# A change to a kernel

A Trainium2 kernel in raw Bass. Each change is traced through the code before it is run; then its result is given, and at the end why.

## The inputs

From the reference program:

~~~python
D_MODEL = 1024
BATCH = 1
SEQ = 512
DEPTH = 2
GRID_W = 64
CTX_LEN = 256
ROPE_THETA = 10000.0
RMS_EPS = 1e-6
GLA_HEADS = 4
GLA_DK = 64
GLA_DV = 128
GLA_RANK = 16
GLA_TAU = 16.0
GLA_CHUNK = 64
SWA_HEADS = 8
SWA_KV_HEADS = 2
SWA_HD = 64
WINDOW = 128
SWA_BLOCK = WINDOW
MLA_HEADS = 8
MLA_Q_RANK = 512
MLA_KV_RANK = 256
MLA_NOPE = 128
MLA_ROPE = 64
MLA_V = 128
MLA_BLOCK = 128
MLA_SCALE = (MLA_NOPE + MLA_ROPE) ** -0.5
N_EXPERTS = 64
TOP_K = 8
N_GROUPS = 8
TOPK_GROUPS = 4
D_EXPERT = 256
D_SHARED = 256
ROUTED_SCALE = 2.5
MOE_BLOCK = 128
EVEN_SPLITS = (GLA_HEADS * GLA_DK, GLA_HEADS * GLA_DK, GLA_HEADS * GLA_DV, GLA_HEADS * GLA_DV, GLA_RANK, GLA_RANK, SWA_HEADS * SWA_HD, SWA_KV_HEADS * SWA_HD, SWA_KV_HEADS * SWA_HD)
EVEN_IN = sum(EVEN_SPLITS)
EVEN_OUT = GLA_HEADS * GLA_DV + SWA_HEADS * SWA_HD
ODD_SPLITS = (MLA_Q_RANK, MLA_KV_RANK, MLA_ROPE)
ODD_IN = sum(ODD_SPLITS)
ODD_OUT = MLA_HEADS * MLA_V
N_EVEN = (DEPTH + 1) // 2
N_ODD = DEPTH // 2
~~~

The reference program's inputs, by name, type and shape:

~~~text
x: float32 [1, 512, 1024]
c: float32 [1, 1024]
ctx: float32 [1, 256, 1024]
c_ctx: float32 [1024]
w_mod: float32 [2, 1024, 6144]
b_mod: float32 [2, 6144]
g_mix_pre: float32 [2, 1024]
g_mix_post: float32 [2, 1024]
g_ffn_pre: float32 [2, 1024]
g_ffn_post: float32 [2, 1024]
w_in_e: float32 [1, 1024, 2336]
gla_wa2: float32 [1, 2, 16, 256]
gla_ba: float32 [1, 2, 256]
gla_norm: float32 [1, 128]
swa_sink: float32 [1, 8]
w_out_e: float32 [1, 1024, 1024]
w_in_o: float32 [1, 1024, 832]
mla_q_norm: float32 [1, 512]
mla_kv_norm: float32 [1, 256]
w_uq: float32 [1, 512, 1536]
w_ukv: float32 [1, 256, 2048]
w_out_o: float32 [1, 1024, 1024]
w_router: float32 [2, 1024, 64]
b_router: float32 [2, 64]
w_exp_gate: float32 [2, 64, 1024, 256]
w_exp_up: float32 [2, 64, 1024, 256]
w_exp_down: float32 [2, 64, 256, 1024]
w_sh_gate: float32 [2, 1024, 256]
w_sh_up: float32 [2, 1024, 256]
w_sh_down: float32 [2, 256, 1024]
~~~

## The kernel

This version passes the check below. Parts that the changes do not touch are left out, as marked.

~~~python
from contextlib import ExitStack
import numpy as np
import concourse.bass as bass
from concourse import mybir
F32 = mybir.dt.float32
I32 = mybir.dt.int32
ALU = mybir.AluOpType
ACT = mybir.ActivationFunctionType
AX = mybir.AxisListType.X
P = 128
D = 1024
KD = D // P
NCTX, NLAT = 256, 512
T = NCTX + NLAT
NT = T // P
CT = NCTX // P
# ... lines 17 to 19 left out
SH, SKV, SHD, WIN = 8, 2, 64, 128
# ... lines 21 to 39 left out
EXPERT_W = 2 * KD * DE + 2 * D
QUADS = 4
LOADED = 4
# ... lines 43 to 47 left out
class Phase:
# ... lines 49 to 58 left out
    def sb(self, name, shape, dt=F32):
        return self.stack.enter_context(self.nc.sbuf_tensor(self.tag + name, shape, dt))
    def ps(self, name, shape, dt=F32):
        return self.stack.enter_context(self.nc.psum_tensor(self.tag + name, shape, dt))
# ... lines 63 to 88 left out
def start(tr):
    nc, dr = tr.nc, tr.dram
    N = 2 * D // 512
    with Phase(nc) as ph:
# ... lines 93 to 103 left out
        with ph.block() as block:
            @block.sync
            def _(sp):
# ... lines 107 to 114 left out
                sp.dma_start(tr.ident[:], dr["c_ident"]).then_inc(h_loaded, 16)
# ... lines 116 to 121 left out
            def _(act):
# ... lines 123 to 132 left out
                nc.scalar.activation(rt[:], tr.h_ss[:], ACT.Sqrt, bias=tr.eps[:, 0:1], scale=1.0 / D).then_inc(rooted, 1)
# ... lines 134 to 166 left out
        self.tr, self.nc = tr, tr.nc
# ... lines 168 to 206 left out
def norm_transpose(tr, layer, uT, load_ahead):
    nc = tr.nc
    with Phase(nc) as ph:
        xn = [ph.sb(f"xn{i}", [P, D]) for i in range(2)]
        pt = [ph.ps(f"pt{i}", [P, 4, P]) for i in range(4)]
        scaled, turned, placed = ph.sem("scaled"), ph.sem("turned"), ph.sem("placed")
        placed_v = ph.sem("placed_v")
        with ph.block() as block:
# ... lines 215 to 218 left out
            def _(act):
                for t in range(NT):
                    s = 1 if t < CT else 0
                    act.wait_ge(turned, 2 * t + 2)
                    for k in range(4, 8):
                        nc.scalar.activation(uT[:, k, t * P:(t + 1) * P], pt[(2 * t + 1) % 4][:, k - 4, :],
                                             ACT.Identity, bias=tr.pre_shift[:, layer, k, s:s + 1],
                                             scale=tr.pre_scale[:, layer, k, s:s + 1]).then_inc(placed, 1)
            @block.vector
            def _(dve):
                def scale(t):
                    if t >= 2:
                        dve.wait_ge(turned, 2 * (t - 1))
                    nc.vector.tensor_scalar(xn[t % 2][:], tr.h[:, t, :], tr.h_rs[:, t:t + 1], None, ALU.mult) \
                        .then_inc(scaled, 1)
# ... lines 234 to 244 left out
            def _(pe):
                for t in range(NT):
                    pe.wait_ge(scaled, t + 1)
                    for half in range(2):
                        if t >= 2:
                            pe.wait_ge(placed if half else placed_v, 4 * (t - 1))
# ... lines 251 to 270 left out
def even_project(tr, uT, qkT, aT, sqT, skT, v, gs, sv, spare, decays, w, w_loaded):
# ... lines 272 to 285 left out
    MC, MBUF, ABUF = 256, 5, 4
    slices = [(0, n) for n in range(2 * D // MC, 6 * D // MC)] + [(1, n) for n in range(6 * D // MC)]
    items = [(i, s) for i, (layer, n) in enumerate(slices) for s in range(1 if layer and n >= 2 * D // MC else 2)]
# ... lines 289 to 294 left out
    with Phase(nc) as ph:
# ... lines 296 to 319 left out
        with ph.block() as block:
            @block.sync
            def _(sp):
# ... lines 323 to 327 left out
                for q in range(ROWS):
                    sp.wait_ge(stored[q], 16 * sum(m // 2 % ROWS == q for m in range(len(items))))
# ... lines 330 to 412 left out
ORDER = [list(range(NT)), list(range(CT))[::-1] + list(range(CT, NT))[::-1]]
# ... lines 414 to 481 left out
def gla_outputs(tr, spare, qa, qb, kb, v, sm, gs, cat):
    nc, dr = tr.nc, tr.dram
    with Phase(nc) as ph:
# ... lines 485 to 499 left out
        with ph.block() as block:
# ... lines 501 to 506 left out
            def _(pe):
# ... lines 508 to 516 left out
                def from_states(c):
                    if c >= 2:
                        pe.wait_ge(out_read, c - 1)
                    own = [d for d in range(2) if c != ORDER[d][0]]
                    for j in range(2):
                        for d in own:
                            x = 2 * d + j
                            mm = nc.tensor.matmul(op[c % 2][0][:, 2 * j:2 * j + 2, :], qa[:, x, c * P:(c + 1) * P],
                                                  sm[:, c, x, :, :], start=(d == own[0]), stop=(d == own[-1]))
# ... lines 526 to 582 left out
            def _(act):
# ... lines 584 to 588 left out
                nc.scalar.activation(rt[:], ss[:], ACT.Sqrt, bias=tr.eps[:, 0:1], scale=1.0 / GDV).then_inc(rooted, 1)
# ... lines 590 to 596 left out
def local_attention(tr, sqT, skT, sv, cat, qkT, aT, qa, kb, carry):
# ... lines 598 to 600 left out
    scale = float(SHD ** -0.5)
    rotating = [sqT[:, i, NCTX:T] for i in range(SH // 2)] + [skT[:, i, NCTX:T] for i in range(SKV)]
    def keys(t):
        if t < CT:
            return list(range(CT)), 0
        near = [j for j in (t - 1, t, t + 1) if CT <= j < NT]
        return list(range(CT)) + near, (1 if t == CT else 0)
    with Phase(nc) as ph:
        s = [ph.sb(f"s{i}", [P, SH, NK]) for i in range(2)]
        pT = ph.sb("pT", [P, CT + 3, SH, P])
# ... lines 611 to 622 left out
        reset = pT[:, CT + 2].rearrange("p h n -> p (h n)")[:, 0:T]
# ... lines 624 to 649 left out
        with ph.block() as block:
# ... lines 651 to 672 left out
            def _(pe):
                def score(t, head):
                    near = keys(t)[0][CT:]
# ... lines 676 to 681 left out
                    if t == CT and head == 0:
# ... lines 683 to 708 left out
                def turn_quad(n):
# ... lines 710 to 715 left out
                    for i in range(4):
                        mm = nc.tensor.transpose(turn[n % 2][:, i, :], s[t % 2][:, 4 * q + i, b * P:(b + 1) * P],
                                                 tr.ident[:])
# ... lines 719 to 731 left out
                def turn_back(t):
# ... lines 733 to 735 left out
                    for i in range(SH // SKV):
                        mm = nc.tensor.transpose(op[:, i, :, :].rearrange("p g e -> p (g e)"), oT[:, i, :], tr.ident[:])
# ... lines 738 to 755 left out
            def _(dve):
# ... lines 757 to 816 left out
                def decays_between(t, i):
                    if 1 <= t < CT + 1 and i in (2, 5):
# ... lines 819 to 828 left out
                def mask_scores(t, head):
                    nk = len(keys(t)[0]) * P
# ... lines 831 to 834 left out
                    nc.vector.tensor_tensor_reduce(s[t % 2][:, head, 0:nk], raw[n % 2][:, NCTX:NCTX + nk],
                                                   mask[:, keys(t)[1], 0:nk], 1.0, NEG, ALU.add, ALU.max,
                                                   top[:, t, head:head + 1]).then_inc(masked, 1)
                def maxima(t):
                    dve.wait_ge(masked, SH * (t + 1))
                    nc.vector.scalar_tensor_tensor(m[:, t, :], top[:, t, :], scale, sink[:], ALU.mult, ALU.max) \
# ... lines 841 to 883 left out
            def _(act):
                def exps(t):
                    nk = len(keys(t)[0]) * P
                    act.wait_ge(negated, t + 1)
                    for head in range(SH):
                        nc.scalar.activation(s[t % 2][:, head, 0:nk], s[t % 2][:, head, 0:nk], ACT.Exp,
                                             bias=nm[:, t, head:head + 1], scale=scale,
# ... lines 891 to 901 left out
                def log_decays():
                    for x in range(4):
                        act.wait_ge(absed, 2 * x + 2)
                        nc.scalar.activation(qa[:, x, :], qa[:, x, :], ACT.Exp, scale=-1.0).then_inc(exped, 1)
# ... lines 906 to 908 left out
                def factors(x):
                    act.wait_ge(relative, x + 2)
                    nc.scalar.activation(qa[:, x, :], kb[:, x, :], ACT.Exp, scale=1.0 / GTAU).then_inc(factor_q, 1)
                    act.wait_ge(factor_q, x + 1)
                    nc.scalar.activation(kb[:, x, :], kb[:, x, :], ACT.Exp, scale=-1.0 / GTAU).then_inc(factor_k, 1)
# ... lines 914 to 936 left out
                for d in range(2):
                    b = ORDER[d][0]
                    for lo, hi in ((0, b), (b + 1, NT)):
                        if lo < hi:
                            nc.scalar.activation(carry[:, d, lo:hi, :], carry[:, d, lo:hi, :], ACT.Exp, scale=1.0 / GTAU)
def even_mixer(tr, layer):
    nc = tr.nc
    with ExitStack() as st:
        def sb(name, shape):
            return st.enter_context(nc.sbuf_tensor(name, shape, F32))
        cat = sb("cat_e", [P, NT, D])
        with ExitStack() as st:
# ... lines 949 to 965 left out
            with ExitStack() as late:
# ... lines 967 to 973 left out
                mix_out(tr, layer, cat, tile_major(cat), list(range(NT)), w_out[:], out_loaded)
        feed_forward(tr, layer, cat, list(range(NT)))
def mod_vector(tr, layer, i, s):
    return tr.mod_row[layer, i, s:s + 1, :].to_broadcast([P, D])
def mix_out(tr, layer, cat, vT, tiles, w, w_loaded):
    nc = tr.nc
    n_t = len(tiles)
    kinds = [0, 1] if tiles[0] < CT else [0]
    with Phase(nc) as ph:
# ... lines 983 to 995 left out
        y_scaled, h_done, scaled, row_done = ph.sem("y_scaled"), ph.sem("h_done"), ph.sem("scaled"), ph.sem("row_done")
        row_stored = [ph.sem(f"row_stored{i}") for i in range(2)]
        v_turned, v_v, v_a = ph.sem("v_turned"), ph.sem("v_placed_v"), ph.sem("v_placed_a")
        with ph.block() as block:
            @block.sync
            def _(sp):
# ... lines 1002 to 1004 left out
                for n, t in enumerate(tiles):
# ... lines 1006 to 1010 left out
            def _(pe):
                def turn_cat(n):
                    for half in range(2):
                        if n:
                            pe.wait_ge(cat_a if half else cat_v, n)
                        for k in range(4):
                            mm = nc.tensor.transpose(cb[half][:, k, :], cat[:, tiles[n], half * 4 + k:D:KD], tr.ident[:])
                        mm.then_inc(cat_turned, 1)
                def turn_v(n):
                    pe.wait_ge(row_done, n + 1)
                    for half in range(2):
                        if n:
                            pe.wait_ge(v_a if half else v_v, n)
                        for k in range(4):
                            mm = nc.tensor.transpose(vb[half][:, k, :], row[n % 2][:, half * 4 + k:D:KD], tr.ident[:])
# ... lines 1026 to 1028 left out
                for n in range(n_t):
# ... lines 1030 to 1035 left out
                    for half in range(2):
                        for k in range(KD):
                            mm = nc.tensor.matmul(yb[n % 2][:, half * 512:(half + 1) * 512], cT[n % 2][:, k, :],
                                                  w[:, k, half * 512:(half + 1) * 512],
# ... lines 1040 to 1045 left out
            def _(act):
# ... lines 1047 to 1051 left out
                def root(n, which, src):
# ... lines 1053 to 1056 left out
                    nc.scalar.activation(rt[:, which, n:n + 1], ss[:, which, n:n + 1], ACT.Sqrt,
                                         bias=tr.eps[:, 0:1], scale=1.0 / D).then_inc(rooted, 1)
                def place_v(n):
                    act.wait_ge(v_turned, 2 * n + 2)
                    nc.scalar.copy(vT[:, tiles[n], 4:8, :], vb[1][:]).then_inc(v_a, 1)
                place_cat(0)
                for n, t in enumerate(tiles):
# ... lines 1064 to 1067 left out
                    act.wait_ge(h_done, n + 1)
# ... lines 1069 to 1073 left out
            def _(dve):
# ... lines 1075 to 1079 left out
                def place_v(n):
                    dve.wait_ge(v_turned, 2 * n + 1)
                    nc.vector.tensor_copy(vT[:, tiles[n], 0:4, :], vb[0][:]).then_inc(v_v, 1)
# ... lines 1083 to 1088 left out
                for n, t in enumerate(tiles):
                    s = 1 if t < CT else 0
# ... lines 1091 to 1098 left out
                    nc.vector.tensor_tensor(tr.h[:, t, :], tr.h[:, t, :], tmp[n % 2][:], ALU.add).then_inc(h_done, 1)
                    dve.wait_ge(h_done, n + 1)
                    invert(n, 1)
                    nc.vector.scalar_tensor_tensor(tmp[n % 2][:], tr.h[:, t, :], rs[:, 1, n:n + 1], mb[:, 1, s, :],
                                                   ALU.mult, ALU.mult).then_inc(scaled, 1)
# ... lines 1104 to 1107 left out
            def _(pool):
                pool.wait_ge(loaded, 16 * 3 * len(kinds))
                for n, t in enumerate(tiles):
                    s = 1 if t < CT else 0
                    pool.wait_ge(scaled, n + 1)
# ... lines 1113 to 1126 left out
def route(tr, layer, vT, picks, tiles, ring, xg, s_hT, s_sg, gu_landed, down_landed):
    nc, dr = tr.nc, tr.dram
    n_t = len(tiles)
    with Phase(nc) as ph:
        wr = ring[:, 0, 2048:2048 + KD * NE].rearrange("p (k e) -> p k e", k=KD)
        bias = ph.sb("bias", [P, NE])
        before, name = ph.sb("before", [P, P]), ph.sb("name", [P, NT, TOPK])
# ... lines 1134 to 1143 left out
        sel = ring[:, 0, 1024:1024 + n_t * NE].rearrange("p (n e) -> p n e", e=NE)
        chosen = ph.sb("chosen", [P, n_t + 1, NE])
        m8 = ring[:, 0, 512:512 + n_t * NG * 8].rearrange("p (n g x) -> p n g x", g=NG, x=8)
# ... lines 1147 to 1178 left out
        lT = ring[:, 0, 0:HALF * P].rearrange("p (n t) -> p n t", t=P)
        s_up = [ring[:, LOADED - 1, EXPERT_W - 512 * (i + 3):EXPERT_W - 512 * (i + 2)] for i in range(2)]
# ... lines 1181 to 1200 left out
        with ph.block() as block:
            @block.sync
            def _(sp):
# ... lines 1204 to 1213 left out
                for slot in range(LOADED - 1):
                    e = sp.value_load(tr.blocks[0:1, OWNERS_AT + slot:OWNERS_AT + slot + 1], min_val=0, max_val=NE - 1)
                    load_gate_up(sp, tr, layer, ring, gu_landed, e, slot)
                    load_down(sp, tr, layer, ring, down_landed, e, slot)
            @block.tensor
            def _(pe):
                pe.wait_ge(loaded, 32)
                for k in range(KD):
                    for hf in range(2):
                        lo = tiles[0] + hf * HALF
# ... lines 1224 to 1226 left out
                def shared_part(first, count):
                    for x in range(first, first + count):
# ... lines 1229 to 1235 left out
                        mm = shared_product(nc, s_gu[g % 3], ring, vT, tiles, parts[g], breadth, k)
# ... lines 1237 to 1240 left out
                for n in range(n_t):
                    side = slice((n // HALF) * NE, (n // HALF + 1) * NE)
                    mm = nc.tensor.transpose(lg[:, n // HALF, (n % HALF) * NE:(n % HALF + 1) * NE], lT[side, n % HALF, :], tr.ident[side, side])
# ... lines 1244 to 1259 left out
                if layer == 0:
                    for i in range(3):
                        mm = nc.tensor.matmul(owner[:, i, :], owners[:, i:i + 1], tr.ident[:], start=True, stop=True)
# ... lines 1263 to 1267 left out
                for n in range(n_t):
# ... lines 1269 to 1271 left out
                    for k in range(TOPK):
                        for hf in range(2):
                            half = slice(hf * P // 2, (hf + 1) * P // 2)
                            mm = nc.tensor.matmul(named[half, :], in_row[:, n % HOTS, k, half], in_block[:, n % HOTS, k, :],
# ... lines 1276 to 1282 left out
            def _(act):
                for i, x in enumerate(("w_sh_gate", "w_sh_up")):
                    d = ring[:, LOADED - 1, 0:2 * KD * DE].rearrange("p (i k n) -> p i k n", i=2, k=KD)[:, i]
# ... lines 1286 to 1308 left out
            def _(dve):
# ... lines 1310 to 1366 left out
                nc.vector.scalar_tensor_tensor(junk[0][:], subs[:], 1.0, tr.ident[:, 0:NE], ALU.mult, ALU.mult,
                                               accum_out=col["subs_col"][:])
                link(nc.vector.scalar_tensor_tensor(junk[1][:], order_key[:], 1.0, tr.ident[:, 0:NE], ALU.mult, ALU.mult,
# ... lines 1370 to 1416 left out
                nc.vector.tensor_scalar(kinds[:, 0, :], tr.ident[:, 0:NE], col["start_col"][:, 0:1], None, ALU.mult)
                nc.vector.tensor_scalar(kinds[:, 1, :], tr.ident[:, 0:NE], col["kind_col"][:, 0:1], None, ALU.mult) \
# ... lines 1419 to 1431 left out
                else:
# ... lines 1433 to 1447 left out
                    nc.vector.tensor_tensor(spread[:].rearrange("p (t x) -> p t x", x=9),
                                            set_row[:].unsqueeze(1).to_broadcast([P, SETS, 9]),
                                            tr.ident[:, 0:SETS].unsqueeze(2).to_broadcast([P, SETS, 9]), ALU.mult) \
# ... lines 1451 to 1502 left out
                for n, t in enumerate(tiles):
# ... lines 1504 to 1513 left out
                half = pair[:, 1:2]
                for at, m, a in ((PAIRS_AT, STEPS / 2, 0.0), (ROUNDS_AT, 1.0, 0.0), (LAST_ROUND_AT, 1.0, -1.0),
                                 (LAST_AT, float(STEPS), -1.0), (LAST_BUT_ONE_AT, float(STEPS), -2.0),
                                 (STORED_AT, 8.0 * STEPS, -16.0), (FREED_AT, 8.0 * STEPS, -8.0 * STEPS - 16.0)):
                    nc.vector.tensor_scalar(tr.blocks[0:1, at:at + 1], half, m, a, ALU.mult, ALU.add)
# ... lines 1519 to 1537 left out
def experts(tr, layer, cat, ring, xg, picks, tiles, s_hT, s_sg, gu_landed, down_landed):
# ... lines 1539 to 1542 left out
    steps = []
    for c, n in enumerate(PATTERN):
        steps += [(c, "whole"), (c, "split")] if n == 2 else [(c, "single")]
    n_t = len(tiles)
    BUFS, HELD = 12, 4
    vT = tile_major(cat)
# ... lines 1549 to 1557 stand in the diff
        junk = ph.sb("junk", [P, len(tiles), TOPK, NE])
        y_idx = [ph.sb(f"y_idx{i}", [P, 1], I32) for i in range(2)]
        idx = [ph.sb(f"idx{i}", [P, QUADS], I32) for i in range(2)]
        xT = [ph.sb(f"xT{i}", [P, KD, P]) for i in range(2)]
        sg, hid = [ph.sb(f"sg{i}", [P, DE]) for i in range(2)], [ph.sb(f"hid{i}", [P, DE]) for i in range(2)]
# ... lines 1563 to 1578 left out
        room = ring[:, 1:LOADED, :].rearrange("p s n -> p (s n)").rearrange("p (i n) -> p i n", n=D)
        got = [room[:, i, :] for i in range(BUFS)]
        fs, sq, h_sq = [room[:, BUFS + i, :] for i in range(2)], room[:, BUFS + 2, :], room[:, BUFS + 3, :]
        post = room[:, BUFS + 4:BUFS + 6, :]
        f = [xT[0][:].rearrange("p k n -> p (k n)"), xT[1][:].rearrange("p k n -> p (k n)"), xg[0][:], xg[1][:]]
        ss, rt, rs = ph.sb("ss", [P, n_t]), ph.sb("rt", [P, n_t]), ph.sb("rs", [P, n_t])
# ... lines 1585 to 1591 stand in the diff
        inverted, scaled, h_done, out_stored = ph.sem("inverted"), ph.sem("scaled"), ph.sem("h_done"), ph.sem("out_stored")
        s_done, s_lit, s_made = ph.sem("shared_done"), ph.sem("shared_lit"), ph.sem("shared_made")
        weights_ready, weighed, taken, s_y_done = (ph.sem(x) for x in ("weights_ready", "weighed", "taken", "s_y_done"))
        s_y_placed, shared_added = ph.sem("s_y_placed"), ph.sem("shared_added")
        def table(eng, at, low, high):
# ... lines 1597 to 1611 left out
        with ph.block() as block:
            @block.sync
            def _(sp):
                y = tr.rows_y.rearrange("(t p k) n -> t p k n", p=P, k=TOPK)
                sp.wait_ge(all_stored, 2)
                for j, (n, k) in enumerate(seq):
                    old = j - BUFS
                    if old in by_pe:
                        sp.wait_ge(taken, by_pe.index(old) + 1)
# ... lines 1621 to 1626 stand in the diff
                    if not first:
                        pool.wait_ge(gathered[q], i * 16 * QUADS)
                        pool.wait_ge(x_turned, g - 1)
                    nc.gpsimd.tensor_copy(idx[q][:], tr.slot_row[:, :, bass.ds(g, 1)].rearrange("p q g -> p (q g)")) \
                        .then_inc(copied, 1)
# ... lines 1632 to 1664 left out
                store(g, g + 1, 0)
                store(g + 1, g + 2, 1)
                before = table(pool, STORED_AT, 16, 16 * PAIRS)
                for q in range(2):
                    pool.wait_ge(stored[q], before + 16)
# ... lines 1670 to 1689 stand in the diff
                def gate_up_of(slot):
                    return ring[:, slot, 0:2 * KD * DE].rearrange("p (i k n) -> p i k n", i=2, k=KD)
                def down_of(slot):
                    return ring[:, slot, 2 * KD * DE:W].rearrange("p (k n) -> p k n", k=2)
                def gate_up_whole(q, g, slot, n):
# ... lines 1695 to 1700 left out
                def gate_up_split(q, g, slot, n, small):
# ... lines 1702 to 1706 left out
                    if small is not None:
                        wa = ring[:, bass.ds(small + slot, 1), 0:2 * KD * DE] \
                            .rearrange("p s (i k n) -> p (s i) k n", i=2, k=KD)
                    for k in range(KD):
                        first, last = k == 0, k == KD - 1
                        nc.tensor.matmul(gu[q][lower, :], xT[q][:, k, lower], wa[:, :, k, :], start=first, stop=last)
                        mm = nc.tensor.matmul(gu[q][upper, :], xT[q][:, k, upper], wb[:, :, k, :], start=first, stop=last)
# ... lines 1714 to 1720 left out
                def down_whole(q, g, slot, n, read):
                    wait_down(g, slot, n, read)
                    w = down_of(slot)
                    for half in range(2):
                        for k in range(2):
                            mm = nc.tensor.matmul(yb[half], hT[q][:, k, :], w[:, k, half * 512:(half + 1) * 512],
                                                  start=(k == 0), stop=(k == 1))
                    mm.then_inc(y_done, 1)
                def down_split(q, g, slot, n, small):
# ... lines 1730 to 1733 left out
                    if small is not None:
                        wa = ring[:, bass.ds(small + slot, 1), 2 * KD * DE:W].rearrange("p s (k n) -> p (s k) n", k=2)
                    for half in range(2):
                        cols = slice(half * 512, (half + 1) * 512)
                        for k in range(2):
                            nc.tensor.matmul(yb[half][lower, :], hT[q][:, k, lower], wa[:, k, cols],
                                             start=(k == 0), stop=(k == 1))
                            mm = nc.tensor.matmul(yb[half][upper, :], hT[q][:, k, upper], wb[:, k, cols],
                                                  start=(k == 0), stop=(k == 1))
                    mm.then_inc(y_done, 1)
                def turn_hidden(q, g):
                    pe.wait_ge(hid_ready, g + 1)
                    for k in range(2):
                        mm = nc.tensor.transpose(hb[:, k, :], hid[q][:, k:DE:2], tr.ident[:])
# ... lines 1748 to 1775 left out
                for x, g in enumerate(left):
                    for k in range(KD):
                        mm = shared_product(nc, s_gu[x], ring, vT, tiles, parts[g], breadth, k)
# ... lines 1779 to 1785 left out
                wd = ring[:, 0, 2 * KD * DE:EXPERT_W].rearrange("p (k n) -> p k n", k=2)
                def shared_down(n):
# ... lines 1788 to 1791 left out
                        steps = last_block(pe) + 1
                        pe.wait_ge(y_v, steps)
                        pe.wait_ge(y_a, steps)
                    if n >= 2:
                        pe.wait_ge(s_y_placed, n - 1)
                    for half in range(2):
# ... lines 1798 to 1818 stand in the diff
                    act.wait_ge(gu_done, g + 1)
                    nc.scalar.activation(sg[q][:], gu[q][:, 0:DE], ACT.Silu).then_inc(silu_done, 1)
                def read_y(q, g, n16):
                    act.wait_ge(y_done, g + 1)
                    if n16 is not None:
# ... lines 1824 to 1828 left out
                def load_couple(load, landed, couple, slot):
                    for i, e in enumerate(owners_of(couple)):
                        load(act, tr, layer, ring, landed, e, slot + i)
                def step_of(s, i, first=False, last=False, freed=None):
                    c = steps[s][0]
                    silu(s % 2, i * STEPS + s)
                    if s + 1 == STEPS or steps[s + 1][0] != c:
                        if not last or c + 2 < WIDTH:
# ... lines 1837 to 1839 left out
                    if s == 0:
                        read_y(1, i * STEPS - 1, freed if last else i * 8 * STEPS - 16)
# ... lines 1842 to 1847 left out
                    if then != c:
                        if not last or then + 2 < WIDTH:
# ... lines 1850 to 1852 left out
                def load_shared_down():
                    act.dma_start(ring[:, 0, 2 * KD * DE:W], dr["w_sh_down"][layer].rearrange("(p k) n -> p (k n)", k=2)) \
# ... lines 1855 to 1869 left out
                load_gate_up(act, tr, layer, ring, gu_landed, e, LOADED - 1)
                act.wait_ge(s_made, (len(left) + 1) // 2)
                load_down(act, tr, layer, ring, down_landed, e, LOADED - 1)
                for s in range(SAME or STEPS):
                    step_of(s, 0, first=True)
                rounds = table(act, LAST_ROUND_AT, FEWEST[0] - 1, MOST[0] - 1) if layer == 0 else round_count(act)
                each_pair(act, rounds, 1, 4 if layer == 0 else 3, turn_of, MOST[layer] + 1)
                n = table(act, LAST_ROUND_AT, FEWEST[layer] - 1, MOST[layer] - 1)
                freed = table(act, FREED_AT, 16, 16 * PAIRS)
                for s in range(SAME, STEPS):
# ... lines 1880 to 1891 stand in the diff
                    act.wait_ge(shared_added, n + 1)
                    if n:
                        act.wait_ge(squared, n)
                    nc.scalar.activation(sq, f[n % HELD], ACT.Square, accum_out=ss[:, n:n + 1]).then_inc(squared, 1)
                    act.wait_ge(squared, n + 1)
                    nc.scalar.activation(rt[:, n:n + 1], ss[:, n:n + 1], ACT.Sqrt, bias=tr.eps[:, 0:1],
                                         scale=1.0 / D).then_inc(rooted, 1)
                def square_h(n):
                    act.wait_ge(h_done, n + 1)
                    if n:
                        act.wait_ge(h_squared, n)
                    nc.scalar.activation(h_sq, tr.h[:, tiles[n], :], ACT.Square,
                                         accum_out=tr.h_ss[:, tiles[n]:tiles[n] + 1]).then_inc(h_squared, 1)
                for n in range(0, n_t, 2):
# ... lines 1906 to 1910 left out
                    if n >= 4 and not last:
# ... lines 1912 to 1915 left out
                if not last:
# ... lines 1917 to 1919 left out
                    nc.scalar.activation(h_rt[:], tr.h_ss[:], ACT.Sqrt, bias=tr.eps[:, 0:1], scale=1.0 / D) \
                        .then_inc(h_rooted, 1)
            @block.vector
            def _(dve):
# ... lines 1924 to 1942 left out
                def pick_weights(ns):
                    for n in ns:
                        for k in range(TOPK):
                            w = nc.vector.scalar_tensor_tensor(junk[:, n, k, :], dest[:, n, :], d8[:, n, k:k + 1], weight[:, n, :],
                                                               ALU.is_equal, ALU.mult, accum_out=tr.w8[:, n, k:k + 1])
# ... lines 1948 to 1957 left out
                third = (len(tiles) + 2) // 3
# ... lines 1959 to 1972 left out
                pick_weights(range(2 * third, len(tiles)))
# ... lines 1974 to 1985 left out
                def finish(n):
                    t = tiles[n]
                    if n == 0:
                        dve.wait_ge(post_loaded, 16 * len(kinds))
                    dve.wait_ge(rooted, n + 1)
                    nc.vector.reciprocal(rs[:, n:n + 1], rt[:, n:n + 1]).then_inc(inverted, 1)
                    dve.wait_ge(inverted, n + 1)
                    if n >= 2:
                        dve.wait_ge(h_done, n - 1)
# ... lines 1995 to 2004 stand in the diff
                    dve.wait_ge(fetched[j % BUFS], 16 * (j // BUFS + 1))
                    if k == 1:
                        if n >= HELD:
                            dve.wait_ge(scaled, n - HELD + 1)
                        nc.vector.tensor_scalar(ft, got[j % BUFS], tr.w8[:, n, k:k + 1], None, ALU.mult) \
                            .then_inc(added, 1)
                    else:
                        dve.wait_ge(added, d - 1)
                        nc.vector.scalar_tensor_tensor(ft, got[j % BUFS], tr.w8[:, n, k:k + 1], ft,
                                                       ALU.mult, ALU.add).then_inc(added, 1)
                    if k == TOPK - 1 and n % 2:
                        for i in (n - 1, n):
                            fi = f[i % HELD]
# ... lines 2018 to 2024 stand in the diff
                if not last:
                    dve.wait_ge(h_rooted, 1)
                    nc.vector.reciprocal(tr.h_rs[:], h_rt[:])
def load_gate_up(eng, tr, layer, ring, landed, e, slot):
    for i, name in enumerate(("w_exp_gate", "w_exp_up")):
        w_dram = tr.dram[name][layer].rearrange("e (p k) n -> p e k n", k=KD)
        d = ring[:, slot, 0:2 * KD * DE].rearrange("p (i k n) -> p i k n", i=2, k=KD)[:, i]
        eng.dma_start(d, w_dram[:, bass.ds(e, 1)].rearrange("p e k n -> p (e k) n")).then_inc(landed[slot], 16)
def load_down(eng, tr, layer, ring, landed, e, slot):
    w_dram = tr.dram["w_exp_down"][layer].rearrange("e (p k) n -> p e (k n)", k=2)
    eng.dma_start(ring[:, slot, 2 * KD * DE:EXPERT_W], w_dram[:, bass.ds(e, 1)].rearrange("p e n -> p (e n)")) \
        .then_inc(landed[slot], 16)
def feed_forward(tr, layer, cat, tiles):
    n_t = len(tiles)
    with ExitStack() as st:
        picks = [st.enter_context(tr.nc.sbuf_tensor(f"{x}{layer}", [P, n_t, n], F32))
                 for x, n in (("dest", NE), ("d8", TOPK), ("weight", NE))]
        ring = st.enter_context(tr.nc.sbuf_tensor(f"ring{layer}", [P, LOADED, EXPERT_W], F32))
# ... lines 2043 to 2046 left out
        s_sg = [ring[:, LOADED - 1, EXPERT_W - 512 * (i + 1):EXPERT_W - 512 * i] for i in range(2)]
        route(tr, layer, tile_major(cat), picks, tiles, ring, xg, s_hT, s_sg, gu_landed, down_landed)
        experts(tr, layer, cat, ring, xg, picks, tiles, s_hT, s_sg, gu_landed, down_landed)
# ... lines 2050 to 2053 left out
def shared_product(nc, out, ring, vT, tiles, part, breadth, k):
    h, f, i = part
    w = ring[:, LOADED - 1, 0:2 * KD * DE].rearrange("p (i k n) -> p i k n", i=2, k=KD)
    lo = tiles[0] + h * breadth
# ... lines 2058 to 2068 left out
def odd_project(tr, uT, cqT, ckvT, krT, w, w_loaded, load_ahead):
# ... lines 2070 to 2072 left out
    with Phase(nc) as ph:
# ... lines 2074 to 2085 left out
        with ph.block() as block:
# ... lines 2087 to 2092 left out
            def _(pe):
# ... lines 2094 to 2099 left out
                def down(t):
# ... lines 2101 to 2103 left out
                    if t >= CT:
# ... lines 2105 to 2111 left out
                def turn(t):
# ... lines 2113 to 2115 left out
                    if t >= CT:
                        for k in range(KQ):
                            nc.tensor.transpose(tq[:, k, :], row[t % 2][:, k:MQR:KQ], tr.ident[:])
                    for k in range(KK):
                        mm = nc.tensor.transpose(tk[:, k, :], row[t % 2][:, MQR + k:MQR + MKR:KK], tr.ident[:])
# ... lines 2121 to 2127 left out
            def _(act):
# ... lines 2129 to 2132 left out
                for t in range(NT):
                    act.wait_ge(down_done, t + 1)
                    for i, (src, width) in enumerate(((qb[t % 2][:], MQR), (kb[t % 2][:, 0:MKR], MKR))):
                        if i == 0 and t < CT:
# ... lines 2137 to 2143 left out
                        nc.scalar.activation(rt[:, t, i:i + 1], ss[:, t, i:i + 1], ACT.Sqrt, bias=tr.eps[:, 0:1],
                                             scale=1.0 / width).then_inc(rooted, 1)
            @block.vector
            def _(dve):
                dve.wait_ge(loaded, 32)
                n = 0
                def place(t):
                    dve.wait_ge(turned, t + 1)
                    if t >= CT:
                        q = t - CT
# ... lines 2154 to 2158 left out
                for t in range(NT):
                    first = 0 if t >= CT else 1
# ... lines 2161 to 2166 left out
                    if t >= CT:
# ... lines 2168 to 2173 left out
def latent_up(tr, cqT, ckvT, qnT, qrT, knT, krT, v, wn, wr, q_loaded):
# ... lines 2175 to 2184 left out
    with Phase(nc) as ph:
# ... lines 2186 to 2202 left out
        with ph.block() as block:
# ... lines 2204 to 2216 left out
            def _(pe):
                def swap_halves(n):
                    if n == 0:
                        pe.wait_ge(rope_loaded, 32)
                    else:
                        at = jobs.index(("qr", n - 1, 0))
# ... lines 2223 to 2276 left out
def latent_attention(tr, qnT, qrT, knT, krT, v, cat, spare, load_ahead):
    nc = tr.nc
    QT = NLAT // P
# ... lines 2280 to 2292 left out
    with Phase(nc) as ph:
        p = [[ph.sb(f"p{i}{x}", [P, T]) for x in range(2)] for i in range(2)]
        own = ph.sb("pT", [P, 2 * NT, NLAT])
# ... lines 2296 to 2306 left out
        room = [[first[:, 0:4], first[:, 4:8], first[:, 8:10], first[:, 10:12]],
                [own[:, 0:4], own[:, 4:8], own[:, 8:10], own[:, 10:12]],
                [qnT[:, 0:4], used_k[:, 0:4], used_k[:, 4:6], qrT[:, 0:2]],
                [own[:, 0:4], own[:, 4:8], own[:, 8:10], own[:, 10:12]]]
# ... lines 2311 to 2314 left out
        with ph.block() as block:
# ... lines 2316 to 2320 left out
            def _(pe):
# ... lines 2322 to 2337 left out
                def turn_probs(u, x):
# ... lines 2339 to 2342 left out
                    for c, (i, b) in enumerate(parts[x]):
                        mm = nc.tensor.transpose(turn[n % 2][:, c, :], p[u % 2][i][:, b * P:(b + 1) * P], tr.ident[:])
                    mm.then_inc(turned, 1)
                def values(couple, piece):
                    i, bs = piece // 2, range(piece % 2 * 3, piece % 2 * 3 + 3)
                    h = couple * 2 + i
                    if piece == 0:
                        last = at["probs", couple * QT + QT - 1, 2]
                        pe.wait_ge(placed_v, drains.count(last + 1, "dve"))
                        pe.wait_ge(placed_a, drains.count(last + 1, "act"))
# ... lines 2353 to 2360 left out
                def turn_back(couple, i):
# ... lines 2362 to 2364 left out
                    for qt in range(QT):
                        mm = nc.tensor.transpose(turn[n % 2][:, qt, :], oT[i][:, qt, :], tr.ident[:])
# ... lines 2367 to 2389 left out
            def _(dve):
# ... lines 2391 to 2404 left out
                def norm(couple, i):
# ... lines 2406 to 2412 left out
                    nc.vector.tensor_tensor(cat[:, CT:NT, h * MV:(h + 1) * MV], turn[n % 2][:],
# ... lines 2414 to 2428 left out
            def _(act):
                def exp(u):
                    for i, (h, qt) in enumerate(heads(u)):
# ... lines 2432 to 2434 left out
                        nc.scalar.activation(p[u % 2][i][:], raw[i][:, 0:T], ACT.Exp, bias=nm[:, h, qt:qt + 1], scale=MSCALE,
# ... lines 2436 to 2460 left out
def odd_mixer(tr, layer):
    nc = tr.nc
    with ExitStack() as st:
        def sb(name, shape):
            return st.enter_context(nc.sbuf_tensor(name, shape, F32))
        cat = sb("cat_o", [P, NT, D])
        with ExitStack() as st:
# ... lines 2468 to 2474 left out
            with ExitStack() as st:
                qnT, qrT = sb("qnT", [P, MH, NLAT]), sb("qrT", [P, MH // 2, NLAT])
                knT, krT, v = sb("knT", [P, MH, T]), sb("krT", [P, T]), sb("v_o", [P, NT, MH * MV])
                with ExitStack() as st:
                    cqT, ckvT = sb("cqT", [P, MQR // P, NLAT]), sb("ckvT", [P, MKR // P, T])
                    with nc.sbuf_tensor("uT_o", [P, KD, T], F32) as uT:
# ... lines 2481 to 2486 left out
            mix_out(tr, layer, cat, tile_major(cat), list(range(CT, NT)), w, out_loaded)
        feed_forward(tr, layer, cat, list(range(CT, NT)))
def build(nc, dram, out):
    tr = Trunk(nc, dram, out)
    with ExitStack() as st:
        def sb(name, shape, dt=F32):
            return st.enter_context(nc.sbuf_tensor(name, shape, dt))
        Phase.opened = 0
        tr.h = sb("h", [P, NT, D])
        tr.slot_pair = sb("slot_pair", [P, MAXBLK + 8], I32)
        tr.slot_row, tr.blocks = sb("slot_row", [P, QUADS, MAXBLK + 8], I32), sb("blocks", [1, TABLE], I32)
        tr.w8 = sb("w8", [P, NT, TOPK])
        tr.pre_scale, tr.pre_shift = sb("pre_scale", [P, DEPTH, KD, 2]), sb("pre_shift", [P, DEPTH, KD, 2])
        tr.silu_c = sb("silu_c", [P, KD, 2])
        tr.h_ss, tr.h_rs = sb("h_ss", [P, NT]), sb("h_rs", [P, NT])
        tr.ident, tr.ones, tr.eps = sb("ident", [P, P]), sb("ones", [P, P]), sb("eps", [P, 1])
        tr.mod_raw = nc.dram_tensor("mod_raw", [DEPTH, 2, 6 * D], F32)
        tr.mod_row = nc.dram_tensor("mod_row", [DEPTH, 4, 2, D], F32)
        tr.rows_x = nc.dram_tensor("rows_x", [T, D], F32)
        tr.rows_y = nc.dram_tensor("rows_y", [T * TOPK, D], F32)
# ... lines 2507 to 2513 left out
def _constants():
# ... lines 2515 to 2521 left out
    half = SHD // 2
    swap = np.zeros((P, P), f32)
    for o in range(P):
        if o % SHD < half:
            swap[o + half, o] = -1.0
        else:
            swap[o - half, o] = 1.0
# ... lines 2529 to 2559 left out
def kernel(**inputs):
# ... lines 2561 to 2565 left out
    for name, a in {**given, **_constants()}.items():
# ... lines 2567 to 2572 left out
~~~

## The check

Each version is built for the chip and then run in the instruction-level simulator with its race detector on. The run must end, and the outputs must be finite and agree with the reference within bounds. A version can fail by a data race, a semaphore race, a deadlock, NaN or inf, wrong values, a read of memory that it has not written, or a refusal by the build. The simulator fills memory that was never written with NaN and refuses most reads of bytes that still belong to an earlier tile.

## Change 1, to the kernel above

~~~diff
--- before.py
+++ after.py
@@ -1549,9 +1549,10 @@
     seq = [(n + i, k) for n in range(0, n_t, 2) for k in range(TOPK) for i in range(2)]
     last = layer == DEPTH - 1
     kinds = [0, 1] if tiles[0] < CT else [0]
-    FOR_PE = (0, 2, 5)
-    by_dve = [j for j, (n, k) in enumerate(seq) if k not in FOR_PE]
-    by_pe = [j for j, (n, k) in enumerate(seq) if k in FOR_PE]
+    for_pe = [(0, 2, 5) if n < n_t - 2 else (0, 2, 4, 6) for n in range(n_t)]
+    by_dve = [j for j, (n, k) in enumerate(seq) if k not in for_pe[n]]
+    by_pe = [j for j, (n, k) in enumerate(seq) if k in for_pe[n]]
+    weighed_at = {nk: x for x, nk in enumerate((n, k) for n in range(n_t) for k in for_pe[n])}
     parts, breadth = shared_parts(n_t)
     left = range(len(parts) - (3, 1)[layer], len(parts))
     with Phase(nc) as ph:
@@ -1585,7 +1586,7 @@
         h_rt = ph.sb("h_rt", [P, NT])
         y_of = [y4[:, 2:4, :], y4[:, 0:2, :]]
         s_gu = [y4[:, 2, :], y4[:, 3, :], y4[:, 1, :]]
-        weigh = ring[:, 0, 0:n_t * len(FOR_PE) * P].rearrange("p (x m) -> p x m", m=P)
+        weigh = ring[:, 0, 0:len(weighed_at) * P].rearrange("p (x m) -> p x m", m=P)
         post_loaded, fetched = ph.sem("post_loaded"), [ph.sem(f"fetched{i}") for i in range(BUFS)]
         added, squared, rooted = ph.sem("added"), ph.sem("squared"), ph.sem("rooted")
         h_squared, h_rooted = ph.sem("h_squared"), ph.sem("h_rooted")
@@ -1621,6 +1622,11 @@
                     if old in by_dve:
                         sp.wait_ge(added, by_dve.index(old) + 1)
                     sp.dma_start(got[j % BUFS], y[tiles[n], :, k, :]).then_inc(fetched[j % BUFS], 16)
+                if last:
+                    for n, t in enumerate(tiles):
+                        sp.wait_ge(h_done, n + 1)
+                        sp.dma_start(tr.out[0, (t - CT) * P:(t - CT + 1) * P, :], tr.h[:, t, :]).then_inc(out_stored, 16)
+                    sp.wait_ge(out_stored, 16 * n_t)
             @block.gpsimd
             def _(pool):
                 def gather(g, q, i, first):
@@ -1670,20 +1676,6 @@
                     pool.sem_inc(all_stored, 1)
                 for s in kinds:
                     pool.dma_start(post[:, s, :], mod_vector(tr, layer, 3, s)).then_inc(post_loaded, 16)
-                def add_h(n):
-                    t = tiles[n]
-                    pool.wait_ge(scaled, n + 1)
-                    nc.gpsimd.tensor_tensor(tr.h[:, t, :], tr.h[:, t, :], fs[n % 2], ALU.add).then_inc(h_done, 1)
-                    if last:
-                        pool.wait_ge(h_done, n + 1)
-                        pool.dma_start(tr.out[0, (t - CT) * P:(t - CT + 1) * P, :], tr.h[:, t, :]).then_inc(out_stored, 16)
-                for n in range(n_t - 2):
-                    add_h(n)
-                if last:
-                    for n, t in list(enumerate(tiles))[-2:]:
-                        pool.wait_ge(h_done, n + 1)
-                        pool.dma_start(tr.out[0, (t - CT) * P:(t - CT + 1) * P, :], tr.h[:, t, :]).then_inc(out_stored, 16)
-                    pool.wait_ge(out_stored, 16 * n_t)
             @block.tensor
             def _(pe):
                 lower, upper = slice(0, SUB), slice(SUB, P)
@@ -1798,21 +1790,21 @@
                         for k in range(2):
                             nc.tensor.matmul(y_of[n % 2][:, half, :], s_hT[:, k, n, :], wd[:, k, half * 512:(half + 1) * 512],
                                              start=(k == 0), stop=False)
-                def choice(n, x):
-                    d, j = n * len(FOR_PE) + x, seq.index((n, FOR_PE[x]))
-                    if n == 0 and x == 0:
+                def choice(n, k):
+                    j, own = seq.index((n, k)), for_pe[n]
+                    if (n, k) == (0, own[0]):
                         pe.wait_ge(weighed, 1)
                     pe.wait_ge(fetched[j % BUFS], 16 * (j // BUFS + 1))
                     for half in range(2):
-                        mm = nc.tensor.matmul(y_of[n % 2][:, half, :], weigh[:, d, :], got[j % BUFS][:, half * 512:(half + 1) * 512],
-                                              start=False, stop=(x == len(FOR_PE) - 1))
+                        mm = nc.tensor.matmul(y_of[n % 2][:, half, :], weigh[:, weighed_at[n, k], :],
+                                              got[j % BUFS][:, half * 512:(half + 1) * 512], start=False, stop=(k == own[-1]))
                     mm.then_inc(taken, 1)
                 for n in range(0, n_t, 2):
                     shared_down(n)
                     shared_down(n + 1)
-                    for x in range(len(FOR_PE)):
-                        choice(n, x)
-                        choice(n + 1, x)
+                    for k in for_pe[n]:
+                        choice(n, k)
+                        choice(n + 1, k)
             @block.scalar
             def _(act):
                 def silu(q, g):
@@ -1880,12 +1872,11 @@
                     step_of(s, n, last=True, freed=freed)
                 read_y(1, last_block(act), table(act, STORED_AT, 16, 16 * PAIRS))
                 act.wait_ge(weights_ready, 1)
-                for n in range(n_t):
-                    for x, k in enumerate(FOR_PE):
-                        w = nc.scalar.activation(weigh[:, n * len(FOR_PE) + x, :], tr.ident[:], ACT.Copy, scale=tr.w8[:, n, k:k + 1])
+                for (n, k), x in weighed_at.items():
+                    w = nc.scalar.activation(weigh[:, x, :], tr.ident[:], ACT.Copy, scale=tr.w8[:, n, k:k + 1])
                 w.then_inc(weighed, 1)
                 def place_y(n):
-                    act.wait_ge(taken, (n - n % 2) * len(FOR_PE) + 2 * len(FOR_PE) - 1 + n % 2)
+                    act.wait_ge(taken, by_pe.index(seq.index((n, for_pe[n][-1]))) + 1)
                     nc.scalar.copy(cat[:, tiles[n], :].rearrange("p (i n) -> p i n", i=2),
                                    y_of[n % 2]).then_inc(s_y_placed, 1)
                 def root(n):
@@ -1995,10 +1986,8 @@
                     nc.vector.scalar_tensor_tensor(fs[n % 2], f[n % HELD], rs[:, n:n + 1],
                                                    post[:, 1 if t < CT else 0, :], ALU.mult, ALU.mult) \
                         .then_inc(scaled, 1)
-                    if n >= n_t - 2:
-                        dve.wait_ge(scaled, n + 1)
-                        dve.wait_ge(h_done, n)
-                        nc.vector.tensor_tensor(tr.h[:, t, :], tr.h[:, t, :], fs[n % 2], ALU.add).then_inc(h_done, 1)
+                    dve.wait_ge(scaled, n + 1)
+                    nc.vector.tensor_tensor(tr.h[:, t, :], tr.h[:, t, :], fs[n % 2], ALU.add).then_inc(h_done, 1)
                 for d, j in enumerate(by_dve):
                     n, k = seq[j]
                     ft = f[n % HELD]
@@ -2018,7 +2007,7 @@
                             dve.wait_ge(added, d + i - n + 1)
                             dve.wait_ge(s_y_placed, i + 1)
                             nc.vector.tensor_tensor(fi, fi, cat[:, tiles[i], :], ALU.add).then_inc(shared_added, 1)
-                    if k == 4 and n >= 2:
+                    if k == 3 and n >= 2:
                         finish(n - 2)
                 finish(n_t - 2)
                 finish(n_t - 1)
~~~

### Trace

1. Hunks in order.
- Setup: `FOR_PE` becomes a per-tile `for_pe`, (0,2,5) and (0,2,4,6) for the last two tiles. `by_dve` and `by_pe` follow it; `weighed_at` maps (n,k) to a slot.
- `weigh` is resized in ring slot 0.
- SP gains the `tr.out` stores, with waits on `h_done` and `out_stored`.
- Pool loses `add_h`, the stores and their waits.
- PE: `choice` is keyed by k, with a new slot index and stop flag.
- ACT: the fill loop of `weigh` and the `taken` count in `place_y`.
- DVE: every `tr.h` add is now here, and the `h_done, n` wait is gone.
- DVE: `finish(n-2)` is triggered at k == 3.

2. Work split. There are 8 choices per tile. Layer 0 has 6 tiles: tiles 0-3 give PE 0,2,5 and DVE 1,3,4,6,7; tiles 4,5 give PE 0,2,4,6 and DVE 1,3,5,7. Every choice is used once. DVE still begins with k=1, which writes `ft`, and ends with k=7, which triggers the shared add. Both tiles of a pair share one tuple, since n_t is 6 or 4. So `dve.wait_ge(added, d - 1)` still names entry d-2, the same tile's previous addition. At the end of a pair, `d + i - n + 1` is d for the even tile and d+1 for the odd one, which are their k=7 entries.

3. Size of `weigh`. Layer 0: 4*3 + 2*4 = 20 slots, 2560 columns (2304 before). Layer 1: 2*3 + 2*4 = 14 slots, 1792 columns (1536 before). Could this reach the shared down weights? They start at 2*KD*DE = 4096 in slot 0, and `EXPERT_W` is 6144. `got` begins in ring slot 1. The 256 added columns lie in the gate/up area of slot 0, whose earlier columns were already written after `read_y(1, last_block(act), ...)`. That wait on the last block's down product stands after every expert gate/up product in PE order. The new columns share that protection.

4. Who writes the new slots? `for (n, k), x in weighed_at.items()` writes x = 0..19 in insertion order, and the last one increments `weighed`. The Trainium skill's PSUM page says ScalarE's queue is strict FIFO, so the last write's increment follows the others. PE waits for `weighed` once before its first choice. The scales `tr.w8[:, n, 4]` and `[..., 6]` come from `pick_weights`, which runs over all TOPK. Where does `weights_ready` increment? That line is left out. ACT formerly needed k=5 of the last tile and now needs k=6. The visible helper writes k to 7 and keeps `w` as the last instruction, and no line shows an earlier increment.

5. `taken`. PE order is pair, then k, then tile, which is the order of `by_pe`. Tile 0: (0,5) is index 4, so the wait is 5 (old formula: 5). Tile 1: 6. Tile 2: 11. Last pair of layer 0: base 12, (4,6) gives 19, (5,6) gives 20, and 20 choices exist. Layer 1: base 6, giving 13 and 14 of 14. SP's `by_pe.index(old) + 1` uses the same list.

6. Accumulation. `shared_down` opens with start on k == 0. The choices add with start=False, and stop falls on k == own[-1], 5 or 6. `place_y` waits for that same matmul. The even tile is read from `y_of[0]`, y4[2:4], while PE writes the odd tile to y4[0:2]: different slices. `shared_down` for n >= 2 still waits for `s_y_placed` at n-1, so the banks are emptied before reuse.

7. Can the ring of 12 fetch buffers block? For pair base n, (n+1,6) is j = 8n+13, whose old is 8n+1, the choice (n+1,0), owned by PE and taken before it. (n,6) frees on (n,0). The k=5 fetches free on 8n-1 or lower, in the earlier pair. So PE's final k=6 depends on no DVE work of its own pair. (n,7) is j = 8n+14 with old (n,1), which DVE consumes before reaching k=3. Each fetch waits for the old consumer, which had waited on the same `fetched` semaphore, so the counts 16*(j//12+1) cannot mix transfers.

8. `finish` at k == 3. The old trigger k == 4 would be missing in the last pair; 3 is in every tile's DVE list. Layer 0: finish(0), finish(1) during tiles 2,3; finish(2), finish(3) during tiles 4,5; then the last two explicitly. Each tile is finished exactly once, in ascending order. Layer 1: 0,1 then 2,3. Does finish(n-2) wait on something behind it? It needs `rooted` n-1, from the earlier pair's shared adds, already issued by DVE at its k=7. Those need `s_y_placed` of the earlier pair, hence PE's choices of that pair. ACT lines 1906-1910 are left out; even if `place_y` of the current pair stood ahead of the root, step 7 shows that PE can reach it.

9. The residual add. DVE writes `fs[n % 2]` with `scaled`, waits `scaled, n + 1`, then adds into `tr.h[:, t, :]`. That wait is needed: the skill's VectorE page says DRAIN does not make a same-engine read-after-write safe. It is present for every n now. Reuse of `fs` for n >= 2 waits `h_done, n - 1`, the add of n-2. `f[n % 4]` reuse at tile 4 waits `scaled, 1`, reached by finish(0) at tile 2.

10. Was the dropped `dve.wait_ge(h_done, n)` load-bearing? It ordered DVE's increments after Pool's. Pool now increments nothing, so all n_t increments come from one strict FIFO engine. The readers, ACT's `square_h(n)` and SP, wait for n+1, which means tiles 0..n are added. The tiles are disjoint slices of `tr.h`, so the adds do not depend on each other. Both SBUF inputs start at partition 0.

11. SP stores. They are issued after all fetches, each after `h_done, n + 1`, when nothing writes `tr.h[:, t, :]` again. Four stores give 64, and `sp.wait_ge(out_stored, 16 * n_t)` asks for 64, the full count before SP leaves. A partial count is never waited on. The source is SBUF, the target DRAM, with no cast, so a plain SP DMA is legal. Waits removed from Pool: `scaled` (now on DVE), `h_done` and `out_stored` (now on SP). Pool's post loads are still awaited by `post_loaded`.

12. Cycle check at the tail. SP's last fetch needs (n_t-1,1) consumed by DVE. DVE's final finishes need ACT roots, and the stores need only `h_done`. No engine waits for a store except SP itself. In layer 0, `square_h` needs adds that DVE makes without waiting for `h_squared` until the end, where `h_rooted` follows.

13. Weighing. The riskiest new accesses are PE's k=6 choices, with their wider `weigh` and their `taken` counts; `act.wait_ge(taken, by_pe.index(...) + 1)` gives 19 and 20 and closes them. The left-out `weights_ready` and ACT order lines leave some residue. No fault is found in the printed lines; the forecast is that the version passes.

Verdict before the run: it passes the check (chance of passing: 90 in 100).

### Result

The version passed the check. It also gave the right result on a Trainium2 chip.

## Why change 1 passed

A near version deadlocked:

~~~text
DeadlockException: Deadlock detected!
simulate(): machine quiescent with 5 timeline(s) still parked — deadlock:
  Core 0: DVE waits for an instruction of its own.
  The program has branches, so an instruction said to be still to come may never run.
  Core 0: DVE is stuck at I-7408 (EventSemaphore, just before kernel.py:1986): p9_inverted (Sem145) is 3 and must be >= 5. DVE I-7413 (Reciprocal, kernel.py:1982) would add 1, but comes 3 instructions after this wait, on the same engine.
[cut]
~~~

From that version to this one:

~~~diff
--- before.py
+++ after.py
@@ -2008,5 +2008,5 @@
                             dve.wait_ge(s_y_placed, i + 1)
                             nc.vector.tensor_tensor(fi, fi, cat[:, tiles[i], :], ALU.add).then_inc(shared_added, 1)
-                    if k == 4 and n >= 2:
+                    if k == 3 and n >= 2:
                         finish(n - 2)
                 finish(n_t - 2)
~~~

The fragile place is the trigger for `finish(n - 2)`, which fires only at a k that DVE handles itself. `for_pe` gives the last two tiles `(0, 2, 4, 6)`, leaving DVE k = 1, 3, 5, 7. The line `if k == 3 and n >= 2:` names a k in every tile's DVE list, so each tile is finished once, in order.

The near version tested `k == 4`. For layer 0, tiles 2 and 3 still reached it, so finish(0) and finish(1) ran and `inverted` became 2. Tiles 4 and 5 have no k = 4 on DVE, so finish(2) and finish(3) were skipped. The closing `finish(n_t - 2)`, that is finish(4), added one reciprocal and then waited for `inverted` at n + 1 = 5. The message shows exactly that: `p9_inverted` is 3 and must be >= 5. The reciprocal still to come, I-7413, is likely finish(5)'s, behind the wait on DVE.

The deciding rule comes from the code and is borne out by the message: `dve.wait_ge(inverted, n + 1)` assumes that finish ran for every earlier tile. Layer 1 would stall likewise, at 1 against 3 (not run). Before this change k = 4 was in every DVE list, because `FOR_PE` was `(0, 2, 5)` throughout.

The trace in hindsight. The forecast was right. Step 8 decided it: it noted that "The old trigger k == 4 would be missing in the last pair" and counted one ascending finish per tile. Step 13 ranked the k = 6 choices as riskiest, while the near run points to the trigger.

Steps 4 and 8 leaned on left-out lines, for `weights_ready` and for the ACT order. The pass shows that neither stops this version in the simulator, and the chip run also gave the right result. Recounted and holding: 20 and 14 weigh slots, `taken` 19 and 20, fetch 8n + 13 freed by 8n + 1, and 64 for the stores.

To carry over. When a change moves items out of a loop's list, check every `if` on the loop value that triggers other work. It must still match for each tile, the last pair included, because later waits count those calls.
